# A change to a kernel

A Trainium2 kernel in Tile. Each change is traced through the code before it is run; then its result is given, and at the end why.

## The inputs

From the reference program:

~~~python
D_MODEL = 1024
BATCH = 1
SEQ = 512
DEPTH = 1
DEC_BATCH = 1
DEC_SEQ = 2048
PAST_LEN = 128
N_HEADS = 8
QK_NOPE = 64
QK_ROPE = 32
V_DIM = 64
Q_RANK = 256
KV_RANK = 128
ATTN_W = N_HEADS * V_DIM
Q_BLOCK = 128
ROPE_THETA = 10000.0
SSM_W = D_MODEL // 2
SSM_GROUP = 16
SSM_GROUPS = SSM_W // SSM_GROUP
SSM_STATE = 64
N_DIR = 2
DT_MIN = 1e-3
DT_MAX = 1e-1
IN_W = Q_RANK + KV_RANK + QK_ROPE + SSM_W
MIX_W = ATTN_W + SSM_W
D_FF = 4 * D_MODEL
EPS = 1e-6
kernel_name = "hymba_s5_mla_encoder"
_first_inputs = setup_inputs
_narrow_inputs = setup_inputs
~~~

The reference program's inputs, by name, type and shape:

~~~text
x_prompt: float32 [1, 512, 1024]
x_sample: float32 [1, 2048, 1024]
norm1_g: float32 [1, 1024]
w_in: float32 [1, 1024, 928]
q_norm_g: float32 [1, 256]
w_uq: float32 [1, 256, 768]
kv_norm_g: float32 [1, 128]
w_ukv: float32 [1, 128, 1024]
lam_re: float32 [1, 2, 32, 64]
lam_im: float32 [1, 2, 32, 64]
log_dt: float32 [1, 2, 32]
b_re: float32 [1, 2, 32, 64, 16]
b_im: float32 [1, 2, 32, 64, 16]
c_re: float32 [1, 2, 32, 16, 64]
c_im: float32 [1, 2, 32, 16, 64]
d_skip: float32 [1, 512]
w_glu: float32 [1, 512, 512]
b_glu: float32 [1, 512]
attn_out_g: float32 [1, 512]
ssm_out_g: float32 [1, 512]
w_out: float32 [1, 1024, 1024]
norm2_g: float32 [1, 1024]
w_mlp1: float32 [1, 1024, 4096]
w_mlp2: float32 [1, 4096, 1024]
final_g: float32 [1024]
~~~

## The kernel

This version passes the check below. Parts that the changes do not touch are left out, as marked.

~~~python
from contextlib import ExitStack
import numpy as np
import concourse.bass as bass
import concourse.tile as tile
from concourse import mybir
F32 = mybir.dt.float32
F32R = mybir.dt.float32r
AF = mybir.ActivationFunctionType
ALU = mybir.AluOpType
AX = mybir.AxisListType
PSUM = bass.MemoryType.PSUM
D = 1024
TP, TS = 512, 2048
T = TP + TS
NB = T // 512
H = 8
G = 32
EPS = 1e-6
SCALE = 1.0 / float(np.sqrt(96.0))
NJ = 322
FF = 4096
NG = 2
ENG = mybir.EngineType
ATT_COST = 1.2
PRE_COST = 1.28
WAIT = 3
DVE_SUM = (2, 4)
POOL_X = ()
GLU_AT = 20
MX = 3
HB = 10
SSM_COST = 8.5
R_COST = 5.2
Q_COST = 1.0
MANUAL = (ENG.PE, ENG.Activation, ENG.DVE, ENG.Pool, ENG.SP)
def order(n):
    return np.arange(n).reshape(n // 8, 8).T.reshape(-1)
def result(gen):
    while True:
        try:
            next(gen)
        except StopIteration as e:
            return e.value
class Weights:
    DMA, HI, LO = 6, 4, 3
    def __init__(self, build, pool, raw_pool, srcs):
        self.build, self.pool, self.raw_pool, self.srcs = build, pool, raw_pool, srcs
        self.raw, self.tiles = {}, {}
        self.n = [0, 0, 0]
        self.clock = self.used = 0
    def load(self, upto):
        while self.n[0] < min(upto, len(self.srcs)):
            raw = self.raw_pool.tile([128, 4, 128], F32, tag="wr", name="wr")
            self.build.dma(raw, self.srcs[self.n[0]][0])
            self.raw[self.n[0]] = raw
            self.n[0] += 1
    def cast(self, upto):
        while self.n[1] < min(upto, len(self.srcs)):
            i = self.n[1]
            self.load(i + 1)
            wh = self.pool.tile([128, 4, 128], F32R, tag="wh", name="wh")
            wl = self.pool.tile([128, 4, 128], F32R, tag="wl", name="wl")
            self.build.hi(wh, self.raw[i])
            self.tiles[i] = (wh, wl)
            self.n[1] += 1
    def rest(self, upto):
        while self.n[2] < min(upto, len(self.srcs)):
            i = self.n[2]
            self.cast(i + 1)
            wh, wl = self.tiles[i]
            self.build.lo(wl, self.raw.pop(i), wh, self.srcs[i][1])
            self.n[2] += 1
    def tick(self):
        c = self.clock
        if c % 1 == 0:
            self.rest(int(c) + self.LO)
        else:
            self.cast(int(c) + self.HI)
            self.load(int(c) + self.DMA)
        self.clock += 0.5
    def take(self):
        self.rest(self.used + 1)
        self.used += 1
        return self.tiles.pop(self.used - 1)
class Build:
    def __init__(self, tc, ins, outs):
        self.tc, self.nc, self.i, self.o = tc, tc.nc, ins, outs
    def dma(self, out, in_):
        self.nc.sync.dma_start(out=out, in_=in_)
    def hi(self, out, in_, **kw):
        self.nc.scalar.activation(out, in_, AF.Copy, **kw)
    def lo(self, out, in_, hi, eng=None):
        (eng or self.nc.vector).tensor_tensor(out, in_, hi.bitcast(F32), ALU.subtract)
    def mm3(self, ps, wh, wl, xh, xl, start=True, stop=True):
        mm = self.nc.tensor.matmul
        mm(ps, wh, xh, start=start, stop=False)
        mm(ps, wh, xl, start=False, stop=False)
        mm(ps, wl, xh, start=False, stop=stop)
    def pool(self, es, side, name, bufs, psum=False):
        kw = {"space": PSUM} if psum else {}
        return es.enter_context(self.tc.tile_pool(name=name, bufs=bufs, side=side, **kw))
    def constants(self, pool):
        nc = self.nc
        self.ones = pool.tile([128, 128], F32, name="ones")
        nc.vector.memset(self.ones, 1.0)
        self.ident = pool.tile([128, 128], F32, name="ident")
        self.dma(self.ident, self.i["ident"])
        self.mhalf = pool.tile([128, 1], F32, name="mhalf")
        nc.vector.memset(self.mhalf, -0.5)
        self.gains = pool.tile([128, 36], F32, name="gains")
# ... lines 111 to 114 left out
    def rstd(self, sq, dim, ps_pool, sp, ptag):
        nc = self.nc
        n = sq.shape[-1] // 128
        st = ps_pool.tile([128, n], F32, tag=ptag, name="stat")
        for j in range(n):
            nc.tensor.matmul(st[:, j:j + 1], sq[:, 128 * j:128 * j + 128], self.ones[:, 0:1], start=True, stop=True)
        c = sp.tile([128, n], F32, tag="stcol", name="stcol")
        nc.vector.tensor_scalar(c, st, 1.0 / dim, EPS, ALU.mult, ALU.add)
        yield
        nc.gpsimd.tensor_tensor(c, c, self.mhalf[:, 0:1].to_broadcast([128, n]), ALU.pow)
        yield
        yield
        r = ps_pool.tile([128, 128 * n], F32, tag=ptag, name="rstd")
        for j in range(n):
            nc.tensor.matmul(r[:, 128 * j:128 * j + 128], c[:, j:j + 1].to_broadcast([128, 128]), self.ident,
                             start=True, stop=True)
        return r
    def load_w(self, pool, raw_pool, name, nk, cols, step, gains=None):
        wh = pool.tile([128, nk, cols], F32R, name=name + "h")
        wl = pool.tile([128, nk, cols], F32R, name=name + "l")
        for k in range(0, nk, step):
            raw = raw_pool.tile([128, step, cols], F32, tag="wraw", name="wraw")
            self.dma(raw, self.i[name][:, k:k + step])
            if gains is None:
                self.hi(wh[:, k:k + step], raw)
                self.lo(wl[:, k:k + step], raw, wh[:, k:k + step])
                continue
            for j in range(step):
                g = gains[:, k + j:k + j + 1]
                self.hi(wh[:, k + j], raw[:, j], scale=g)
                self.nc.vector.scalar_tensor_tensor(wl[:, k + j], raw[:, j], g, wh[:, k + j].bitcast(F32),
                                                    ALU.mult, ALU.subtract)
        return wh, wl
    def ssum(self, x, n, sp, tag):
        nc = self.nc
        w = x.shape[-1]
        sq = sp.tile([128, n, w], F32, tag=tag, name=tag)
        for k in range(n):
            nc.scalar.activation(sq[:, k], x[:, k], AF.Square)
        m = n
        while m > 1:
            m //= 2
            nc.gpsimd.tensor_tensor(sq[:, 0:m], sq[:, 0:m], sq[:, m:2 * m], ALU.add)
        return sq[:, 0]
    def project_in(self, es, name, tiles, nt, xbufs, hbufs, stats, cost):
        nc = self.nc
        S = "right"
# ... lines 162 to 173 left out
        for t0 in range(0, T, nt):
# ... lines 175 to 177 left out
            if stats:
                x = xr.tile([128, 8, nt], F32, tag="x", name="x")
# ... lines 180 to 182 left out
            else:
                xs = []
                for k in range(0, 8, 2):
                    x = xr.tile([128, 2, nt], F32, tag="x", name="x")
                    self.dma(x, self.i["xT"][:, k:k + 2, t0:t0 + nt])
                    xs += [x[:, 0], x[:, 1]]
            for k in range(8):
                h_ = xp.tile([128, nt], F32R, tag="xh", name="xh")
                l_ = xp.tile([128, nt], F32R, tag="xl", name="xl")
# ... lines 192 to 195 left out
            if stats:
                acc = sp.tile([128, nt], F32, tag="acc", name="acc", bufs=2)
                add = nc.vector if b in DVE_SUM else nc.gpsimd
                for k in range(8):
                    sq = acc if k == 0 else sp.tile([128, nt], F32, tag="sq", name="sq", bufs=4)
# ... lines 201 to 205 left out
            todo = [(c0, mm, store, pm.tile([128, nt], F32, tag="mm", name="mm")) for c0, mm, store in tiles[:nps]]
# ... lines 207 to 210 left out
            for c0, mm, store in tiles[nps:]:
                ps = pm.tile([128, nt], F32, tag="mm", name="mm")
# ... lines 213 to 216 left out
            for c0, mm, store, ps in todo:
                o = op.tile([128, nt], F32, tag="o", name="o")
# ... lines 219 to 221 left out
    def store_u(self, m):
        def store(t0, o):
            if t0 < TP:
                d = self.uT[m][:, t0 // 64:(t0 + o.shape[1]) // 64, 0:64]
                j = 64
            else:
                d = self.uT[m][:, (t0 - TP) // 256:(t0 - TP + o.shape[1]) // 256, 64:320]
                j = 256
            self.dma(d, o.rearrange("p (t j) -> p t j", j=j))
        return store
    def store_c(self, m, mm):
        def store(t0, o):
            c = t0 % 512
            self.dma(self.cT[t0 // 512][m, 0:mm, c:c + o.shape[1]], o)
        return store
    def phase_qkv(self, es):
        tc, nc = self.tc, self.nc
        S = "right"
        wp = self.pool(es, S, "a3w", 1)
        rp = self.pool(es, S, "a3r", 1)
        sp = self.pool(es, S, "a3s", 1)
# ... lines 243 to 247 left out
        def norm_split(src, n, gains, dim, tag):
            c = sp.tile([128, n, 512], F32, tag="c" + tag, name="c" + tag)
            self.dma(c, src.rearrange("m p t -> p m t"))
            sq = self.ssum(c, n, sp, "sq")
            r = result(self.rstd(sq, dim, pm, sp, "mm"))
            ch = sp.tile([128, n, 512], F32R, tag="ch" + tag, name="ch" + tag)
            cl = sp.tile([128, n, 512], F32R, tag="cl" + tag, name="cl" + tag)
            for k in range(n):
                nc.vector.scalar_tensor_tensor(c[:, k], c[:, k], gains[:, k:k + 1], r, ALU.mult, ALU.mult)
                self.hi(ch[:, k], c[:, k])
                self.lo(cl[:, k], c[:, k], ch[:, k])
            return ch, cl
        def put(ps, store):
            o = op.tile([128, 2, 512], F32R, tag="qk", name="qk")
            self.hi(o[:, 0], ps)
            self.lo(o[:, 1], ps, o[:, 0])
            store(o.bitcast(F32))
        for b in range(NB):
            tok = slice(b * 512, (b + 1) * 512)
            cq_t = sp.tile([128, 512], F32, tag="cos", name="cos")
            sn_t = sp.tile([128, 512], F32, tag="sin", name="sin")
            sk_t = sp.tile([64, 512], F32, tag="sik", name="sik")
# ... lines 270 to 274 left out
            kr = sp.tile([64, 512], F32, tag="kr", name="kr")
            self.dma(kr, self.cT[b][3, 0:64])
            t1 = sp.tile([32, 512], F32, tag="t1", name="t1")
            t2 = sp.tile([32, 512], F32, tag="t2", name="t2")
            nc.vector.tensor_tensor(t1, kr[0:32], cq_t[0:32], ALU.mult)
            nc.vector.tensor_tensor(t2, kr[32:64], sk_t[32:64], ALU.mult)
            nc.vector.tensor_tensor(t1, t1, t2, ALU.add)
            ko = op.tile([32, 2, 512], F32R, tag="qk", name="kro")
            self.hi(ko[:, 0], t1)
# ... lines 284 to 286 left out
            for m in range(4):
                ps = pm.tile([128, 512], F32, tag="mm", name="mm")
                self.mm3(ps, kvh[:, 0, cols(m)], kvl[:, 0, cols(m)], ckh[:, 0], ckl[:, 0])
                def store(o, m=m):
                    self.dma(self.Ks[b][2 * m:2 * m + 2], o)
                put(ps, store)
                yield 1.2 * Q_COST
            for t in range(4):
                ps = pm.tile([128, 512], F32, tag="mm", name="mm")
                tt = slice(t * 128, (t + 1) * 128)
                self.mm3(ps, ckh[:, 0, tt], ckl[:, 0, tt], kvh[:, 0, 512:], kvl[:, 0, 512:])
                vo = op.tile([128, 4, 4, 64], F32R, tag="qk", name="vo")
                pv = ps.rearrange("p (a e d) -> p a e d", a=4, e=2)
                self.hi(vo[:, :, 1:3], pv)
                self.lo(vo[:, :, 0:4:3], pv, vo[:, :, 1:3])
                self.dma(self.Vs[b][t], vo.rearrange("p a (e s) d -> p (a e) (s d)", e=2).bitcast(F32))
                yield 1.2 * Q_COST
            rp_ = []
            for m in (4, 5, 0, 1, 2, 3):
                ps = pm.tile([128, 512], F32, tag="mm", name="mm")
                for k in range(2):
                    self.mm3(ps, uqh[:, k, cols(m)], uql[:, k, cols(m)], cqh[:, k], cql[:, k], k == 0, k == 1)
                if m < 4:
                    def store(o, m=m):
                        self.dma(self.Qs[b][2 * m:2 * m + 2, 0:64], o)
                    put(ps, store)
                else:
                    c_ = sp.tile([128, 512], F32, tag=f"rc{m}", name=f"rc{m}")
                    s_ = sp.tile([128, 512], F32, tag=f"rs{m}", name=f"rs{m}")
                    nc.vector.tensor_tensor(c_, ps, cq_t, ALU.mult)
                    nc.vector.tensor_tensor(s_, ps, sn_t, ALU.mult)
                    rp_.append((c_, s_))
                    if m == 5:
# ... lines 320 to 322 left out
                        for r_, c_ in ((0, c1), (1, c2)):
                            def store(o, r_=r_):
                                self.dma(self.Qs[b][:, 64 + 16 * r_:80 + 16 * r_], o)
                            put(c_, store)
                yield 2.0 * Q_COST
    def cmul(self, outr, outi, ar, ai, br, bi, t, engs, conj=False):
        e1, e2 = engs
        t1, t2 = t
        e1.tensor_tensor(t1, ar, br, ALU.mult)
        e2.tensor_tensor(t2, ai, bi, ALU.mult)
        e1.tensor_tensor(outr, t1, t2, ALU.add if conj else ALU.subtract)
        e2.tensor_tensor(t1, ai, br, ALU.mult)
        e1.tensor_tensor(t2, ar, bi, ALU.mult)
        e2.tensor_tensor(outi, t1, t2, ALU.subtract if conj else ALU.add)
    def ssm_prep(self, kp, tp):
        nc = self.nc
        V, S = nc.vector, nc.scalar
        def t32(name, pool=tp, n=32):
            return pool.tile([128, n], F32, name=name)
        par = tp.tile([128, 3, 32], F32, name="par")
# ... lines 343 to 366 left out
        P = tp.tile([128, 2, 32, 9], F32, name="P")
        tm = tp.tile([128, 2, 32, 16], F32, name="tm")
# ... lines 369 to 380 left out
        e8 = tp.tile([128, 2, 32], F32, name="e8")
# ... lines 382 to 390 left out
        self.r8 = kp.tile([128, 32], F32, name="r8")
# ... lines 392 to 394 left out
        self.pin = kp.tile([128, 2, 32, 8], F32, name="pin")
        pw = tp.tile([128, 2, 32, 8], F32, name="pw")
# ... lines 397 to 400 left out
        self.pout = kp.tile([128, 2, 32, 8], F32, name="pout")
# ... lines 402 to 411 left out
        bf = tp.tile([128, 2, 32], F32, name="bf")
# ... lines 413 to 415 left out
        B = tp.tile([128, 2, 32, 16], F32, name="B")
        self.dma(B, self.i["Bm"])
        self.bb = kp.tile([128, 2, 32, 16], F32, name="bb")
# ... lines 419 to 421 left out
        self.C = kp.tile([128, 2, 32, 16], F32, name="C")
        self.dma(self.C, self.i["Cm"])
        self.nCi = kp.tile([128, 32, 16], F32, name="nCi")
        V.tensor_scalar(self.nCi, self.C[:, 1], -1.0, None, ALU.mult)
        self.Cz = kp.tile([128, 2, 32, 2, 16], F32, name="Cz")
# ... lines 427 to 431 left out
        self.Dc = kp.tile([128, 32], F32, name="Dc")
        self.dma(self.Dc, self.i["Dm"])
        self.mask = kp.tile([128, NJ], F32, name="mask")
        self.dma(self.mask, self.i["mask"])
        self.Es = kp.tile([128, 2, 32, 32], F32, name="Es")
        self.Ek = kp.tile([128, 4, 3, 32], F32, name="Ek")
        E, te = self.Es, tp.tile([128, 2, 32, 16], F32, name="te")
        st_ = tp.tile([128, 2, 32], F32, name="step")
# ... lines 440 to 444 left out
        while w < 512:
# ... lines 446 to 453 left out
            t1, nx = t32("sqe"), tp.tile([128, 2, 32], F32, tag="nx", name="nx")
# ... lines 455 to 461 left out
    def ssm(self, es):
        tc, nc = self.tc, self.nc
        V, S, GP = nc.vector, nc.scalar, nc.gpsimd
        L = "left"
# ... lines 466 to 471 left out
        NU = 2
        Ub = [bp.tile([128, NJ], F32, name=f"U{n}") for n in range(NU)]
# ... lines 474 to 476 left out
        def prep(gb):
            gs = slice(NG * gb, NG * gb + NG)
            shp = [128, NG, 8, 16]
            tm = bp.tile([128, 2, NG, 8, 16], F32, tag="tm", name="tm")
            bh = lambda x: x.unsqueeze(3).to_broadcast(shp)
            bt = lambda x: x.unsqueeze(2).to_broadcast(shp)
            M = bp.tile([128, 2, NG, 8, 16], F32, tag="M", name="M")
            self.cmul(M[:, 0], M[:, 1], bh(self.pin[:, 0, gs]), bh(self.pin[:, 1, gs]),
                      bt(self.bb[:, 0, gs]), bt(self.bb[:, 1, gs]), (tm[:, 0], tm[:, 1]), (GP, GP))
            O = bp.tile([128, 2, NG, 8, 16], F32, tag="O", name="O")
# ... lines 487 to 495 left out
            Oh = wp.tile([128, 2, NG, 128], F32R, tag="Oh", name="Oh")
            Ol = wp.tile([128, 2, NG, 128], F32R, tag="Ol", name="Ol")
# ... lines 498 to 500 left out
            dd = bp.tile([128, NG, 16], F32, tag="dd", name="dd")
            V.tensor_tensor(dd, self.ident[:, 0:16].unsqueeze(1).to_broadcast([128, NG, 16]),
                            self.Dc[:, gs].unsqueeze(2).to_broadcast([128, NG, 16]), ALU.mult)
            ws = bp.tile([128, NG, 2, 16], F32, tag="ws", name="ws")
            kw = ps_y.tile([128, NG, 2, 16], F32, tag="y", name="kw")
# ... lines 506 to 514 left out
            W = self.Wd[gb]
# ... lines 516 to 519 left out
            Tr = bp.tile([128, NG, 128], F32, tag="Tr", name="Tr")
# ... lines 521 to 524 left out
            Th = wp.tile([128, NG, 128], F32R, tag="Th", name="Th")
            Tl = wp.tile([128, NG, 128], F32R, tag="Tl", name="Tl")
            self.hi(Th, Tr)
            self.lo(Tl, Tr, Th, GP)
            Mh = wp.tile([128, 2, NG, 128], F32R, tag="Mh", name="Mh")
            Ml = wp.tile([128, 2, NG, 128], F32R, tag="Ml", name="Ml")
            tr = ps_y.tile([128, 2, NG, 128], F32, tag="y", name="tr")
# ... lines 532 to 537 left out
        def front(gg):
            U = Ub[gg % NU]
# ... lines 540 to 543 left out
            Uh = gp.tile([128, NJ], F32R, tag="Uh", name="Uh")
            Ul = gp.tile([128, NJ], F32R, tag="Ul", name="Ul")
            self.hi(Uh, U)
            self.lo(Ul, U, Uh, GP)
            E = gp.tile([128, 3, NJ], F32, tag="E", name="E")
            GP.tensor_copy(E[:, 0:2, 0:32], self.Es[:, :, gg])
            te = bp.tile([128, 2, 2, 128], F32, tag="te", name="te")
# ... lines 551 to 558 left out
            dec = ps_d.tile([128, NJ], F32, tag="dec", name="dec")
            S.activation(dec, self.mask, AF.Copy, scale=self.r8[:, gg:gg + 1])
            return Uh, Ul, E, dec
        def core(gg, ws, fr):
# ... lines 563 to 567 left out
            St = ps_s.tile([128, 2, 512], F32, tag="S", name="S")
# ... lines 569 to 571 left out
            r1 = gp.tile([128, 2, NJ], F32, tag="r1", name="r1")
# ... lines 573 to 587 left out
            x1 = gp.tile([128, 2, NJ], F32, tag="x1", name="x1", bufs=1)
# ... lines 589 to 591 left out
            Xh = gp.tile([128, 2, NJ], F32R, tag="Xh", name="Xh")
            Xl = gp.tile([128, 2, NJ], F32R, tag="Xl", name="Xl")
            self.hi(Xh, Yv)
            self.lo(Xl, Yv, Xh)
            yp = ps_y.tile([128, NJ], F32, tag="y", name="yp")
# ... lines 597 to 599 left out
            ge = gp.tile([128, NJ], F32, tag="ge", name="ge")
# ... lines 601 to 616 left out
    def load_glu(self, k):
        self.dma(self.w_raw, self.i["w_glu"][:, k])
        self.hi(self.w_glu[0][:, k], self.w_raw)
        self.lo(self.w_glu[1][:, k], self.w_raw, self.w_glu[0][:, k])
    def glu(self, es, wp):
        tc, nc = self.tc, self.nc
        L = "left"
        gp = self.pool(es, L, "gg", 2)
        op = self.pool(es, L, "go", 2)
        pm = self.pool(es, L, "gps", 2, True)
        wh, wl = self.w_glu
        bg = wp.tile([128, 2, 4], F32, name="bg")
        self.dma(bg[:, 0], self.i["b_glu"])
        nc.vector.tensor_scalar(bg[:, 1], bg[:, 0], 0.5, None, ALU.mult)
        for b in range(NB):
            g = gp.tile([128, 4, 512], F32, tag="g", name="g")
            gv = g.rearrange("p m (t j) -> p m t j", j=(64 if b == 0 else 256))
            for m in range(4):
                if b == 0:
                    self.dma(gv[:, m], self.gT[m, :, ::-1, 0:64])
                else:
                    self.dma(gv[:, m], self.gT[m, :, 9 - 2 * b:7 - 2 * b if b < 4 else None:-1, 65:321])
            gh = gp.tile([128, 4, 512], F32R, tag="gh", name="gh")
            gl = gp.tile([128, 4, 512], F32R, tag="gl", name="gl")
            self.hi(gh, g)
            self.lo(gl, g, gh)
            for m in range(4):
                c = slice(128 * m, 128 * m + 128)
                ps = pm.tile([128, 512], F32, tag="mm", name="mm")
                for k in range(4):
                    self.mm3(ps, wh[:, k, c], wl[:, k, c], gh[:, k], gl[:, k], k == 0, k == 3)
                th = op.tile([128, 512], F32, tag="th", name="th")
                nc.scalar.activation(th, ps, AF.Tanh, scale=0.5, bias=bg[:, 1, m:m + 1])
                nc.vector.tensor_scalar(th, th, 0.5, 0.5, ALU.mult, ALU.add)
                so = op.tile([128, 512], F32, tag="so", name="so")
                nc.vector.tensor_tensor(so, th, g[:, m], ALU.mult)
                self.dma(self.sT[b][:, m], so)
                yield 2.6
    def attention(self, es):
        tc, nc = self.tc, self.nc
        V, S, GP, PE = nc.vector, nc.scalar, nc.gpsimd, nc.tensor
        R = "right"
        cp = self.pool(es, R, "tc", 1)
        qp = self.pool(es, R, "tq", 2)
        pp = self.pool(es, R, "tp", 4)
        ep = self.pool(es, R, "te", 1)
# ... lines 663 to 665 left out
        Vt = [cp.tile([128, 16, 3, 64], F32R, name=f"V{n}") for n in range(2)]
        Kt = [cp.tile([97, 4, 2, 512], F32R, name=f"K{n}") for n in range(2)]
        onesel = cp.tile([128, 2, 128], F32, name="onesel")
        for e in range(2):
# ... lines 670 to 672 left out
            V.tensor_copy(Kt[e][96:97, :, 0], self.ones[96:97, 0:1].unsqueeze(2).to_broadcast([1, 4, 512]))
        prompt = [[(h, 0, h // 2, 1) for h in hs] for hs in ((0, 2), (4, 6), (1, 3), (5, 7))]
        sample = [[(h, b, 0, 4) for b in qb] for qb in ((1, 2), (3, 4)) for h in range(H)]
        def load_q(job):
            q = qp.tile([97, 2, 2, 512], F32R, tag="q", name="q")
            (h, b, _, n), (h2, b2, _, _) = job
            src = self.Qs[b:b2 + 1, h] if n > 1 else self.Qs[b, h:h2 + 1:2]
            self.dma(q[0:96].bitcast(F32), src.rearrange("b p c j -> p b c j"))
            return q
        def load_k(e, k, r):
            self.dma(Kt[e][0:64].bitcast(F32), k.rearrange("b p c j -> p b c j"))
            self.dma(Kt[e][64:96].bitcast(F32), r.rearrange("b p c j -> p b c j"))
        def load_v(e, v):
            self.dma(Vt[e][:, :, e:e + 2].bitcast(F32), v.rearrange("b t p d -> p (b t) d"))
        def load(job):
            h = job[0][0]
            load_k(h % 2, self.Ks[1:5, h], self.Kr[1:5])
            return load_q(job)
        def load_vs(job):
            h = job[0][0]
            load_v(h % 2, self.Vs[1:5, :, :, h])
        def maxpass(job, q):
            mx = ep.tile([128, 8, 4], F32, tag="mx", name="mx")
            nc_ = job[0][3]
            for i in range(8):
                h, _, c0, _ = job[i // 4]
                for c in range(nc_):
                    if st["alone"] and (i + c) % MX:
                        ps = ps_s.tile([128, 512], F32, tag="s", name="m")
                    else:
                        ps = ps_m.tile([128, 512], F32, tag="m", name="m")
                    PE.matmul(ps, q[0:96, i // 4, 0, i % 4 * 128:i % 4 * 128 + 128],
                              Kt[h % 2][0:96, c0 + c, 0], start=True, stop=True)
                    V.tensor_reduce(mx[:, i, c:c + 1], ps, AX.X, ALU.max)
                    yield
            if nc_ > 1:
                m1 = ep.tile([128, 8], F32, tag="m1", name="m1")
                V.tensor_reduce(m1, mx, AX.X, ALU.max)
            else:
                m1 = mx[:, :, 0]
            yield
            ps = ps_m.tile([128, 512], F32, tag="m", name="mt")
            PE.transpose(ps[0:8, 0:128], m1, self.ident)
            nm = ep.tile([8, 128], F32R, tag="nm", name="nm")
            S.activation(nm, ps[0:8, 0:128], AF.Copy, scale=-1.0)
            for i in range(2):
                self.dma(q[96:97, i, 0].bitcast(F32), nm[4 * i:4 * i + 4].bitcast(F32))
            yield
        class Half:
            def __init__(self, key, q, i):
                self.h, self.b, self.c0, slots = key
                self.e, self.q, self.n = self.h % 2, q[:, i], 4 * slots
                self.prev = self.acc = self.A = None
        late, ready = [], []
        st = {"n": 0, "open": None, "fin": None, "free": -1, "done": 0, "alone": False}
        def tick(a=None, i=0):
            st["n"] += 1
            n = st["n"]
            if a is not None:
                k, q = Kt[a.e], a.q
                b, ks = a.c0 + i // 4, slice(i % 4 * 128, i % 4 * 128 + 128)
                ps = ps_s.tile([128, 512], F32, tag="s", name="s")
                PE.matmul(ps, k[0:96, b, 1, ks], q[0:96, 0], start=True, stop=False)
                PE.matmul(ps, k[0:96, b, 0, ks], q[0:96, 1], start=False, stop=False)
                PE.matmul(ps, k[0:97, b, 0, ks], q[0:97, 0], start=False, stop=True)
                ph = pp.tile([128, 512], F32R, tag="ph", name="ph")
                pl = pp.tile([128, 512], F32R, tag="pl", name="pl")
                S.activation(ps, ps, AF.Exp, scale=SCALE)
                self.hi(ph, ps)
            yield
            if st["fin"] is not None:
                finish(st["fin"])
                st["fin"], st["open"], st["free"] = None, None, n
            for _ in range(2):
                if not ready or ready[0][0] >= n:
                    break
                _, o, j, h_, l_ = ready[0]
                if st["open"] is not o:
                    if st["open"] is not None or st["free"] >= n:
                        break
                    st["open"] = o
                    o.A = ps_a.tile([128, 512], F32, tag="A", name="A")
                    o.B = ps_a.tile([128, 512], F32, tag="B", name="B")
                ready.pop(0)
                v, t = Vt[o.e], 4 * o.c0 + j
                vb = v[:, t, 0:2] if o.e else v[:, t, 1:3]
                PE.matmul(o.A, v[:, t, o.e:o.e + 2].rearrange("p a d -> p (a d)"), h_,
                          start=(j == 0), stop=(j == o.n - 1))
                PE.matmul(o.B, vb.rearrange("p a d -> p (a d)"), l_, start=(j == 0), stop=False)
                if j == o.n - 1:
                    st["fin"] = o
                    break
            while late:
                o, j, ps_, h_, l_ = late.pop(0)
                self.lo(l_, ps_, h_)
                if j == 0:
                    o.prev = h_
                elif j == 1:
                    o.acc = ep.tile([128, 512], F32, tag="acc", name="acc", bufs=2)
                    GP.tensor_tensor(o.acc, o.prev.bitcast(F32), h_.bitcast(F32), ALU.add)
                else:
                    GP.tensor_tensor(o.acc, o.acc, h_.bitcast(F32), ALU.add)
                ready.append((n, o, j, h_, l_))
            if a is not None:
                late.append((a, i, ps, ph, pl))
        def finish(a):
# ... lines 779 to 782 left out
            al = ep.tile([128, 512], F32, tag="al", name="al")
            bt = ep.tile([128, 512], F32, tag="bt", name="bt")
# ... lines 785 to 793 left out
        def flush():
            while late or ready or st["fin"] is not None:
                result(tick())
                yield 0.6
        def run(job, q, nx, nq, late_v, begin):
            n, done = 8 * job[0][3], 0
            mp = maxpass(nx, nq) if nx else None
            n_max = 2 + 8 * nx[0][3] if nx else 0
            halves = [Half(key, q, i) for i, key in enumerate(job)]
            st["alone"] = not begin
            for s in range(n):
                if s == 6 and late_v:
                    load_vs(nx)
                t = tick(halves[s * 2 // n], s % (n // 2))
                for x in (0.5, 1):
                    next(t, None)
                    while mp and done * (n - 2 - begin) < n_max * (s + x - begin):
                        next(mp, None)
                        done += 1
                    yield ATT_COST / 2
            st["alone"] = True
            for _ in mp or ():
                pass
            st["alone"] = False
        for e in range(2):
            load_k(e, self.Ks[0, e::2], self.Kr[0:1].to_broadcast([4, 32, 2, 512]))
            if e == 0:
                qs = {0: load_q(prompt[0])}
            self.dma(Vt[e].rearrange("p (h t) s d -> p h t s d", h=4)[:, :, :, e:e + 2].bitcast(F32),
                     self.Vs[0, :, :, e::2].rearrange("t p h d -> p h t d"))
        jobs = prompt + sample
        np_ = len(prompt)
        result(maxpass(jobs[0], qs[0]))
        for j, job in enumerate(jobs):
            if j == np_:
                yield "manual"
            nx = jobs[j + 1] if j + 1 < len(jobs) else None
            big = nx and j + 1 >= np_
            if nx:
                qs[j + 1] = load(nx) if big else load_q(nx)
            yield from run(job, qs.pop(j), nx, qs.get(j + 1), big, 5 if j >= np_ else 0)
        yield from flush()
    def split(self, dst_h, dst_l, src, eng=None):
        self.hi(dst_h, src)
        self.lo(dst_l, src, dst_h, eng)
    def norm(self, xs, dim, pp):
        acc = self.mt.tile([128, 512], F32, tag="acc", name="acc", bufs=1)
        for k, x in enumerate(xs):
            self.add_square(acc, x, k)
            yield
        yield
        return (yield from self.rstd(acc, dim, pp, self.mt, "p"))
    def add_square(self, acc, x, k):
        if k == 0:
            self.nc.scalar.activation(acc, x, AF.Square)
            return
        t = self.mt.tile([128, 512], F32, tag="sq", name="sq", bufs=2)
        self.nc.scalar.activation(t, x, AF.Square)
        self.nc.gpsimd.tensor_tensor(acc, acc, t, ALU.add)
    def mlp_pre(self, b, hx, pp, wo):
        nc = self.nc
        V, S, GP = nc.vector, nc.scalar, nc.gpsimd
        tok = slice(b * 512, (b + 1) * 512)
        x = hx.tile([128, 8, 512], F32, tag="xa", name="xa")
        h = hx.tile([128, 8, 512], F32R, tag="h", name="h")
        l = hx.tile([128, 8, 512], F32R, tag="l", name="l")
        cs = self.mt.tile([128, 8, 4], F32, tag="cs", name="cs", bufs=1)
# ... lines 861 to 864 left out
        for _ in range(WAIT if b < 2 else 10):
# ... lines 866 to 870 left out
        def scale(ks, r):
            prev = None
            for k in ks:
                V.scalar_tensor_tensor(x[:, k], x[:, k], self.gm[:, k:k + 1], r, ALU.mult, ALU.mult)
                self.hi(h[:, k], x[:, k])
                if prev is not None:
                    self.lo(l[:, prev], x[:, prev], h[:, prev])
                prev = k
                yield
            self.lo(l[:, prev], x[:, prev], h[:, prev])
        def rows():
            for k in range(4):
                rr = self.mt.tile([128, 512], F32, tag="rr", name="rr", bufs=2)
                for e in range(2):
                    self.dma(rr[64 * e:64 * e + 64], dr[2 * k + e:2 * k + e + 1].to_broadcast([64, 512]))
                yield rr
        rs = rows()
# ... lines 888 to 900 left out
        acc = self.mt.tile([128, 512], F32, tag="acc", name="acc", bufs=1)
        for m in range(8):
            ps = pp.tile([128, 512], F32, tag="p", name="ps")
# ... lines 904 to 917 left out
        h = hx.tile([128, 8, 512], F32R, tag="h", name="h")
        l = hx.tile([128, 8, 512], F32R, tag="l", name="l")
        prev = None
        for k in range(8):
            t = self.mt.tile([128, 512], F32, tag="sq", name="t", bufs=2)
# ... lines 923 to 927 left out
    def mlp(self, b, side):
        nc = self.nc
        V, S, GP = nc.vector, nc.scalar, nc.gpsimd
# ... lines 931 to 933 left out
        def step():
            nonlocal todo
            for f in later.pop(0) if later else ():
                f()
            self.ws.tick()
            if todo is None:
                todo = side()
            if todo is not None:
                next(todo, None)
        def hidden():
            ps = self.mp.tile([128, 512], F32, tag="p", name="ps")
# ... lines 945 to 952 left out
            t = self.mt.tile([128, 512], F32, tag="t", name="t", bufs=2)
            zh = self.mz.tile([128, 512], F32R, tag="zh", name="zh")
            zl = self.mz.tile([128, 512], F32R, tag="zl", name="zl")
# ... lines 956 to 959 left out
        def project(zs, final):
            for m0 in (0, 4):
                ws = [self.ws.take() for _ in range(2)]
                for m in range(4):
                    step()
                    ps = self.mp.tile([128, 512], F32, tag="p", name="ps")
                    for j, ((wh, wl), (zh, zl)) in enumerate(zip(ws, zs)):
                        self.mm3(ps, wh[:, m], wl[:, m], zh, zl, j == 0, j == 1)
                        yield 0.64
                    V.tensor_tensor(xa[:, m0 + m], ps, xa[:, m0 + m], ALU.add)
                    if final is not None:
                        self.add_square(final, xa[:, m0 + m], m0 + m)
# ... lines 972 to 980 left out
        acc = self.mt.tile([128, 512], F32, tag="acc", name="acc", bufs=1)
# ... lines 982 to 986 left out
    def mlp_tail(self, b, pp):
        xa = self.streams[b][2]
        yield
        r = yield from self.rstd(self.sq, D, pp, self.mt, "p")
        yield
        for k in range(8):
            self.nc.vector.scalar_tensor_tensor(xa[:, k], xa[:, k], self.gf[:, k:k + 1], r, ALU.mult, ALU.mult)
            if k % 2:
                self.dma(self.o["yT"][:, k - 1:k + 1, b * 512:(b + 1) * 512], xa[:, k - 1:k + 1])
            yield
    def w_list(self, kind):
        P, V = self.nc.gpsimd, self.nc.vector
        if kind == "out":
            return [(self.i["w_out"][m][:, k:k + 4], V) for m in range(8) for k in (4, 0)]
        out = []
        nf = FF // 128
        for f in range(nf):
            out += [(self.i["w1"][f][:, k:k + 4], V if f == 0 else P) for k in (0, 4)]
            if f % 2 == 0 and f or f == nf - 1:
                f0 = f - 1 if f == nf - 1 else f - 2
                out += [(self.i["w2"][f0 + j][:, k:k + 4], V) for k in (0, 4) for j in range(2)]
        return out
    def mlps(self):
        yield "manual"
        self.streams = {}
        with ExitStack() as es, ExitStack() as es_r:
            L = "left"
# ... lines 1014 to 1022 left out
            def costed(gen):
                for c in gen:
                    yield c or PRE_COST
# ... lines 1026 to 1035 left out
                def gen():
                    if b > 1:
                        yield from self.mlp_tail(b - 1, mp)
                        yield from (None for _ in range(40))
                    if b + 1 < NB:
                        yield from self.mlp_pre(b + 1, hr if b % 2 else hl, mp, wo)
# ... lines 1042 to 1066 left out
    def left(self, upto):
        with ExitStack() as gl:
            wp = self.pool(gl, "left", "gw", 1)
            self.w_glu = [wp.tile([128, 4, 512], F32R, name="w_glu" + c) for c in "hl"]
            self.w_raw = wp.tile([128, 512], F32, name="w_raw")
            with ExitStack() as keep:
                kp = self.pool(keep, "left", "sk", 1)
                self.rs1 = kp.tile([128, NB, 512], F32, name="rs1")
                with ExitStack() as es:
                    yield from self.ssm_prep(kp, self.pool(es, "left", "st", 1))
                yield "u01"
                with ExitStack() as es:
                    yield from self.ssm(es)
                yield "proj"
            self.flags.add("ssm")
            yield from self.glu(gl, wp)
        if upto < 4:
            return
        yield from self.mlps()
    def right(self, upto):
        u = [self.store_u(m) for m in range(4)]
        c = [self.store_c(m, mm) for m, mm in enumerate((128, 128, 128, 64))]
        with ExitStack() as es:
            yield from self.project_in(es, "w_u", [(0, 128, u[0]), (128, 128, u[1])], 512, 2, 10, True, 5.2)
        self.flags.add("u01")
        with ExitStack() as es:
            tiles = [(0, 128, u[2]), (128, 128, u[3]), (256, 128, c[0]), (384, 128, c[1]),
                     (512, 128, c[2]), (640, 64, c[3])]
            yield from self.project_in(es, "w_r", tiles, 256, 3, HB, False, R_COST)
        self.flags |= {"u23", "proj"}
        with ExitStack() as es:
            yield from self.phase_qkv(es)
        if upto < 3:
            return
        yield "ssm"
        with ExitStack() as es:
            yield from self.attention(es)
        self.flags.add("attend")
    def run(self, upto=99):
        self.scratch()
        self.flags = set()
        with ExitStack() as root:
            self.constants(self.pool(root, "left", "const", 1))
            threads = [self.left(upto), self.right(upto)]
            state = drive([[0.0, i, g, None] for i, g in enumerate(threads)], self.flags)
            if state:
                self.flags.add("manual")
                with self.tc.manual_schedule(engines=set(MANUAL)):
                    drive(state, self.flags)
def drive(state, flags):
    while state:
        ready = [s for s in state if s[3] is None or s[3] in flags]
# ... lines 1119 to 1135 left out
def layouts(inputs):
    f = {k: np.asarray(v) for k, v in inputs.items()}
    A = np.ascontiguousarray
# ... lines 1139 to 1144 left out
    kr = w[:, :, 384:416]
# ... lines 1146 to 1159 left out
    d["cosT"] = A(np.tile(cos, (8, 1)))
    d["sinT"] = A(np.tile(sin, (8, 1)))
# ... lines 1162 to 1182 left out
def finish(yT):
    y = np.asarray(yT).transpose(1, 0, 2).reshape(D, T).T
    outs = []
    for y_, n in ((y[:TP], TP), (y[TP:], TS)):
        o = np.empty((1, n, D), np.float32)
        o[0, order(n)] = y_
        outs.append(o)
    return tuple(outs)
def kernel(**inputs):
    import concourse.bacc as bacc
    from concourse.bass_utils import run_bass_kernel_spmd
    nc = bacc.Bacc("TRN2", target_bir_lowering=False, num_devices=1)
    arrays = layouts(inputs)
    ins = {k: nc.dram_tensor(k, v.shape, mybir.dt.from_np(v.dtype), kind="ExternalInput").ap()
           for k, v in arrays.items()}
    outs = {"yT": nc.dram_tensor("yT", (128, 8, T), F32, kind="ExternalOutput").ap()}
    with tile.TileContext(nc, schedule_with_timeline_sim=True) as tc:
        Build(tc, ins, outs).run()
    r = run_bass_kernel_spmd(nc, [arrays], core_ids=[0])
    return finish(r.results[0]["yT"])
~~~

## The check

Each version is built for the chip and then run in the instruction-level simulator with its race detector on. The run must end, and the outputs must be finite and agree with the reference within bounds. A version can fail by a data race, a semaphore race, a deadlock, NaN or inf, wrong values, a read of memory that it has not written, or a refusal by the build. The simulator fills memory that was never written with NaN and refuses most reads of bytes that still belong to an earlier tile. Tile gives a tile its slot at its first write; tiles of one tag take their slots in the order in which the code first writes them, while other ready work may be reordered; a deadlock over slots is found when the kernel is built.

## Change 1, to the kernel above

~~~diff
--- before.py
+++ after.py
@@ -27,6 +27,9 @@
 DVE_SUM = (2, 4)
 POOL_X = ()
 GLU_AT = 20
+GLU_LAG = 0.0
+QB = 1
+PT = 2
 MX = 3
 HB = 10
 SSM_COST = 8.5
@@ -246,21 +249,29 @@
         uqh, uql = self.load_w(wp, rp, "w_uq", 2, 768, 1)
         cols = lambda m: slice(m * 128, (m + 1) * 128)
         def norm_split(src, n, gains, dim, tag):
-            c = sp.tile([128, n, 512], F32, tag="c" + tag, name="c" + tag)
+            c = sp.tile([128, n, 512], F32, tag="c" + tag, name="c" + tag, bufs=QB)
             self.dma(c, src.rearrange("m p t -> p m t"))
             sq = self.ssum(c, n, sp, "sq")
             r = result(self.rstd(sq, dim, pm, sp, "mm"))
-            ch = sp.tile([128, n, 512], F32R, tag="ch" + tag, name="ch" + tag)
-            cl = sp.tile([128, n, 512], F32R, tag="cl" + tag, name="cl" + tag)
+            ch = sp.tile([128, n, 512], F32R, tag="ch" + tag, name="ch" + tag, bufs=QB)
+            cl = sp.tile([128, n, 512], F32R, tag="cl" + tag, name="cl" + tag, bufs=QB)
             for k in range(n):
                 nc.vector.scalar_tensor_tensor(c[:, k], c[:, k], gains[:, k:k + 1], r, ALU.mult, ALU.mult)
                 self.hi(ch[:, k], c[:, k])
                 self.lo(cl[:, k], c[:, k], ch[:, k])
             return ch, cl
-        def put(ps, store):
+        turn = [0]
+        def evac(ps):
+            turn[0] += 1
+            if turn[0] % PT:
+                return ps, nc.vector
+            o = op.tile([128, 512], F32, tag="ev", name="ev")
+            nc.scalar.activation(o, ps, AF.Copy)
+            return o, nc.gpsimd
+        def put(src, store):
             o = op.tile([128, 2, 512], F32R, tag="qk", name="qk")
-            self.hi(o[:, 0], ps)
-            self.lo(o[:, 1], ps, o[:, 0])
+            self.hi(o[:, 0], src[0])
+            self.lo(o[:, 1], src[0], o[:, 0], src[1])
             store(o.bitcast(F32))
         for b in range(NB):
             tok = slice(b * 512, (b + 1) * 512)
@@ -272,10 +283,10 @@
             self.dma(sk_t[32:64], self.i["sinK"][:, tok])
             ckh, ckl = norm_split(self.cT[b][2:3], 1, self.gkv, 128, "k")
             cqh, cql = norm_split(self.cT[b][0:2], 2, self.gq, 256, "q")
-            kr = sp.tile([64, 512], F32, tag="kr", name="kr")
+            kr = sp.tile([128, 512], F32, tag="rc5", name="kr")[0:64]
             self.dma(kr, self.cT[b][3, 0:64])
-            t1 = sp.tile([32, 512], F32, tag="t1", name="t1")
-            t2 = sp.tile([32, 512], F32, tag="t2", name="t2")
+            t1 = sp.tile([128, 512], F32, tag="rc4", name="t1")[0:32]
+            t2 = sp.tile([128, 512], F32, tag="rs4", name="t2")[0:32]
             nc.vector.tensor_tensor(t1, kr[0:32], cq_t[0:32], ALU.mult)
             nc.vector.tensor_tensor(t2, kr[32:64], sk_t[32:64], ALU.mult)
             nc.vector.tensor_tensor(t1, t1, t2, ALU.add)
@@ -289,16 +300,17 @@
                 self.mm3(ps, kvh[:, 0, cols(m)], kvl[:, 0, cols(m)], ckh[:, 0], ckl[:, 0])
                 def store(o, m=m):
                     self.dma(self.Ks[b][2 * m:2 * m + 2], o)
-                put(ps, store)
+                put(evac(ps), store)
                 yield 1.2 * Q_COST
             for t in range(4):
                 ps = pm.tile([128, 512], F32, tag="mm", name="mm")
                 tt = slice(t * 128, (t + 1) * 128)
                 self.mm3(ps, ckh[:, 0, tt], ckl[:, 0, tt], kvh[:, 0, 512:], kvl[:, 0, 512:])
                 vo = op.tile([128, 4, 4, 64], F32R, tag="qk", name="vo")
-                pv = ps.rearrange("p (a e d) -> p a e d", a=4, e=2)
+                pv, eng = evac(ps)
+                pv = pv.rearrange("p (a e d) -> p a e d", a=4, e=2)
                 self.hi(vo[:, :, 1:3], pv)
-                self.lo(vo[:, :, 0:4:3], pv, vo[:, :, 1:3])
+                self.lo(vo[:, :, 0:4:3], pv, vo[:, :, 1:3], eng)
                 self.dma(self.Vs[b][t], vo.rearrange("p a (e s) d -> p (a e) (s d)", e=2).bitcast(F32))
                 yield 1.2 * Q_COST
             rp_ = []
@@ -309,7 +321,7 @@
                 if m < 4:
                     def store(o, m=m):
                         self.dma(self.Qs[b][2 * m:2 * m + 2, 0:64], o)
-                    put(ps, store)
+                    put(evac(ps), store)
                 else:
                     c_ = sp.tile([128, 512], F32, tag=f"rc{m}", name=f"rc{m}")
                     s_ = sp.tile([128, 512], F32, tag=f"rs{m}", name=f"rs{m}")
@@ -323,7 +335,7 @@
                         for r_, c_ in ((0, c1), (1, c2)):
                             def store(o, r_=r_):
                                 self.dma(self.Qs[b][:, 64 + 16 * r_:80 + 16 * r_], o)
-                            put(c_, store)
+                            put((c_, nc.gpsimd), store)
                 yield 2.0 * Q_COST
     def cmul(self, outr, outi, ar, ai, br, bi, t, engs, conj=False):
         e1, e2 = engs
@@ -673,8 +685,8 @@
             V.tensor_copy(Kt[e][96:97, :, 0], self.ones[96:97, 0:1].unsqueeze(2).to_broadcast([1, 4, 512]))
         prompt = [[(h, 0, h // 2, 1) for h in hs] for hs in ((0, 2), (4, 6), (1, 3), (5, 7))]
         sample = [[(h, b, 0, 4) for b in qb] for qb in ((1, 2), (3, 4)) for h in range(H)]
-        def load_q(job):
-            q = qp.tile([97, 2, 2, 512], F32R, tag="q", name="q")
+        def load_q(job, pool=qp):
+            q = pool.tile([97, 2, 2, 512], F32R, tag="q", name="q")
             (h, b, _, n), (h2, b2, _, _) = job
             src = self.Qs[b:b2 + 1, h] if n > 1 else self.Qs[b, h:h2 + 1:2]
             self.dma(q[0:96].bitcast(F32), src.rearrange("b p c j -> p b c j"))
@@ -692,7 +704,7 @@
             h = job[0][0]
             load_v(h % 2, self.Vs[1:5, :, :, h])
         def maxpass(job, q):
-            mx = ep.tile([128, 8, 4], F32, tag="mx", name="mx")
+            mx = ep.tile([128, 8, 4], F32, tag="mx", name="mx", bufs=2)
             nc_ = job[0][3]
             for i in range(8):
                 h, _, c0, _ = job[i // 4]
@@ -706,14 +718,14 @@
                     V.tensor_reduce(mx[:, i, c:c + 1], ps, AX.X, ALU.max)
                     yield
             if nc_ > 1:
-                m1 = ep.tile([128, 8], F32, tag="m1", name="m1")
+                m1 = ep.tile([128, 8], F32, tag="m1", name="m1", bufs=2)
                 V.tensor_reduce(m1, mx, AX.X, ALU.max)
             else:
                 m1 = mx[:, :, 0]
             yield
             ps = ps_m.tile([128, 512], F32, tag="m", name="mt")
             PE.transpose(ps[0:8, 0:128], m1, self.ident)
-            nm = ep.tile([8, 128], F32R, tag="nm", name="nm")
+            nm = ep.tile([8, 128], F32R, tag="nm", name="nm", bufs=2)
             S.activation(nm, ps[0:8, 0:128], AF.Copy, scale=-1.0)
             for i in range(2):
                 self.dma(q[96:97, i, 0].bitcast(F32), nm[4 * i:4 * i + 4].bitcast(F32))
@@ -724,7 +736,7 @@
                 self.e, self.q, self.n = self.h % 2, q[:, i], 4 * slots
                 self.prev = self.acc = self.A = None
         late, ready = [], []
-        st = {"n": 0, "open": None, "fin": None, "free": -1, "done": 0, "alone": False}
+        st = {"n": 0, "open": None, "fin": None, "free": -1, "done": 0, "alone": False, "v": None}
         def tick(a=None, i=0):
             st["n"] += 1
             n = st["n"]
@@ -795,43 +807,58 @@
             while late or ready or st["fin"] is not None:
                 result(tick())
                 yield 0.6
-        def run(job, q, nx, nq, late_v, begin):
-            n, done = 8 * job[0][3], 0
-            mp = maxpass(nx, nq) if nx else None
-            n_max = 2 + 8 * nx[0][3] if nx else 0
+        def run(job, q, plan):
+            n = 8 * job[0][3]
+            done = [0] * len(plan)
             halves = [Half(key, q, i) for i, key in enumerate(job)]
-            st["alone"] = not begin
             for s in range(n):
-                if s == 6 and late_v:
-                    load_vs(nx)
+                if s == 6 and st["v"] is not None:
+                    load_vs(st["v"])
+                    st["v"] = None
                 t = tick(halves[s * 2 // n], s % (n // 2))
                 for x in (0.5, 1):
                     next(t, None)
-                    while mp and done * (n - 2 - begin) < n_max * (s + x - begin):
-                        next(mp, None)
-                        done += 1
+                    for i, (mp, total, s0, s1) in enumerate(plan):
+                        while done[i] < total and done[i] * (s1 - s0) < total * (s + x - s0):
+                            next(mp, None)
+                            done[i] += 1
                     yield ATT_COST / 2
-            st["alone"] = True
-            for _ in mp or ():
-                pass
-            st["alone"] = False
+        own = ExitStack()
+        pq = self.pool(own, R, "tpq", 2)
         for e in range(2):
             load_k(e, self.Ks[0, e::2], self.Kr[0:1].to_broadcast([4, 32, 2, 512]))
             if e == 0:
-                qs = {0: load_q(prompt[0])}
+                qs = {0: load_q(prompt[0], pq)}
             self.dma(Vt[e].rearrange("p (h t) s d -> p h t s d", h=4)[:, :, :, e:e + 2].bitcast(F32),
                      self.Vs[0, :, :, e::2].rearrange("t p h d -> p h t d"))
         jobs = prompt + sample
         np_ = len(prompt)
+        first = None
+        st["alone"] = True
         result(maxpass(jobs[0], qs[0]))
         for j, job in enumerate(jobs):
-            if j == np_:
-                yield "manual"
-            nx = jobs[j + 1] if j + 1 < len(jobs) else None
-            big = nx and j + 1 >= np_
-            if nx:
-                qs[j + 1] = load(nx) if big else load_q(nx)
-            yield from run(job, qs.pop(j), nx, qs.get(j + 1), big, 5 if j >= np_ else 0)
+            plan = []
+            if j < np_:
+                if j + 1 < np_:
+                    qs[j + 1] = load_q(jobs[j + 1], pq)
+                    plan.append((maxpass(jobs[j + 1], qs[j + 1]), 10, 0, 6))
+                if j == np_ - 2:
+                    qs[np_] = load(jobs[np_])
+                    first = maxpass(jobs[np_], qs[np_])
+                    st["v"] = jobs[np_]
+                    plan.append((first, 10, 2, 8))
+                elif j == np_ - 1:
+                    plan.append((first, 24, 0, 6))
+            else:
+                if j == np_:
+                    own.close()
+                    st["alone"] = False
+                    yield "manual"
+                if j + 1 < len(jobs):
+                    qs[j + 1] = load(jobs[j + 1])
+                    st["v"] = jobs[j + 1]
+                    plan.append((maxpass(jobs[j + 1], qs[j + 1]), 34, 5, 30))
+            yield from run(job, qs.pop(j), plan)
         yield from flush()
     def split(self, dst_h, dst_l, src, eng=None):
         self.hi(dst_h, src)
@@ -1071,7 +1098,6 @@
             self.w_raw = wp.tile([128, 512], F32, name="w_raw")
             with ExitStack() as keep:
                 kp = self.pool(keep, "left", "sk", 1)
-                self.rs1 = kp.tile([128, NB, 512], F32, name="rs1")
                 with ExitStack() as es:
                     yield from self.ssm_prep(kp, self.pool(es, "left", "st", 1))
                 yield "u01"
@@ -1079,6 +1105,7 @@
                     yield from self.ssm(es)
                 yield "proj"
             self.flags.add("ssm")
+            yield GLU_LAG
             yield from self.glu(gl, wp)
         if upto < 4:
             return
@@ -1086,14 +1113,16 @@
     def right(self, upto):
         u = [self.store_u(m) for m in range(4)]
         c = [self.store_c(m, mm) for m, mm in enumerate((128, 128, 128, 64))]
-        with ExitStack() as es:
-            yield from self.project_in(es, "w_u", [(0, 128, u[0]), (128, 128, u[1])], 512, 2, 10, True, 5.2)
-        self.flags.add("u01")
-        with ExitStack() as es:
-            tiles = [(0, 128, u[2]), (128, 128, u[3]), (256, 128, c[0]), (384, 128, c[1]),
-                     (512, 128, c[2]), (640, 64, c[3])]
-            yield from self.project_in(es, "w_r", tiles, 256, 3, HB, False, R_COST)
-        self.flags |= {"u23", "proj"}
+        with ExitStack() as keep:
+            self.rs1 = self.pool(keep, "right", "rs", 1).tile([128, NB, 512], F32, name="rs1")
+            with ExitStack() as es:
+                yield from self.project_in(es, "w_u", [(0, 128, u[0]), (128, 128, u[1])], 512, 2, 10, True, 5.2)
+            self.flags.add("u01")
+            with ExitStack() as es:
+                tiles = [(0, 128, u[2]), (128, 128, u[3]), (256, 128, c[0]), (384, 128, c[1]),
+                         (512, 128, c[2]), (640, 64, c[3])]
+                yield from self.project_in(es, "w_r", tiles, 256, 3, HB, False, R_COST)
+            self.flags |= {"u23", "proj"}
         with ExitStack() as es:
             yield from self.phase_qkv(es)
         if upto < 3:
~~~

### Trace

1. The hunks, in order.
   - Constants: `GLU_LAG = 0.0`, `QB = 1`, `PT = 2`.
   - `norm_split`: `bufs=QB` on the `c`, `ch` and `cl` tags.
   - New `evac`, with tag `ev` in `op`. `put` now takes a (source, engine) pair.
   - `kr`, `t1` and `t2` move to tags `rc5`, `rc4` and `rs4`.
   - K, V and Q evacuation goes through `evac`; the rope outputs use gpsimd for `lo`.
   - `load_q` gains a pool argument; `mx`, `m1` and `nm` get two buffers; `st` gains `"v"`.
   - `run` takes a `plan`; pool `tpq` is opened and closed by `own`; the prompt jobs are replanned.
   - `rs1` moves from pool `sk` (left) to pool `rs` (right); `yield GLU_LAG` is added.

2. `evac`. `turn[0]` goes 1, 2, 3, and so on. Odd values return `(ps, nc.vector)`; even values write `o` with a Copy on ScalarE and return `(o, nc.gpsimd)`. Does gpsimd ever meet PSUM, which the Trainium skill's PSUM page forbids? On even turns `lo` reads `o` and the hi half, both SBUF, and writes the `qk` tile, also SBUF. On odd turns the engine is vector, with a single PSUM input. Both pairings are legal. The fp32 copy changes no value, so hi and lo still sum to the same source.

3. The V path. `pv` becomes [128, 4, 2, 64]. The output `vo[:, :, 0:4:3]` has free dims 4, 2, 64, three in all. Gpsimd already runs three free dims in `cmul` with shape [128, NG, 8, 16], and already writes F32R in `self.lo(Tl, Tr, Th, GP)`. The middle half `vo[:, :, 1:3]` is written by `hi` before `lo` reads it, and all four `e` slots are filled before the DMA. Nothing is left unwritten.

4. `put((c_, nc.gpsimd), store)`. Are `c1` and `c2` in SBUF? Their derivation (three lines) is left out. The printed inputs are `c_` and `s_`, both `sp` tiles, and `sp` is opened without `psum`. The printed lines show no PSUM source. Every printed `put` call passes a pair; left-out lines cannot be checked.

5. Shared tags with one buffer in `sp`. In block b the order on `rc5` is `kr`, then `c_` at m=5, then `kr` of b+1. On `rc4` it is `t1`, `c_` at m=4, next `t1`; `rs4` is the same with `t2`. Can a tile wait for a later one? `kr` is last read in print by the two mults, before the K loop. `t1` feeds `ko` before m=4. `c_` of block b is last read by the rope `put` at m=5, before block b+1 begins. Every release precedes the next first write in code order, so there is no cycle. Partitions read (`kr[0:32]`, `kr[32:64]`, `t1`, `t2` at 0:32) are those written, and `kr[32:64]` starts in the same quadrant as `sk_t[32:64]`.

6. Q tiles. Prompt jobs 0 to 3 take `tpq` slots 0, 1, 0, 1. Job 2 loads at the start of run(1), after job 0's last score matmul; job 3 loads at the start of run(2), after job 1's. Sample jobs use `qp`: job 4 is loaded at j=2, job 5 at j=4, job 6 at j=5 once run(4) has been issued. Two slots suffice for each.

7. K tile overwritten early. `load(jobs[np_])` at j=2 has h=0, so it writes `Kt[0]`. Prompt heads are (0,2), (4,6), (1,3), (5,7). From j=2 on both halves have e=1, and `maxpass(jobs[3])` also reads `Kt[1]`. The last even reader is run(1), already issued. Row 96 is untouched because the load writes 0:96. The `Ks`, `Kr` and `Qs` sources were all stored by `phase_qkv`, which finishes before attention starts.

8. V tile overwritten early. `load_vs` now runs in run(2) at s=6 and writes `Vt[0]`. How late does job 1 read it? Scores of tick i are ready at i+1 and multiplied from i+2. Halves of four give last products at ticks 6, 10, 14 and 18; the last of job 1 is tick 18. Job 2 starts at tick 17, and s=6 is tick 23. The products of tick 18 are therefore issued before the load, and Tile orders the overwrite after them. Later readers up to job 4 use `Vt[1]`. For job 5, `st["v"]` is set at j=4 and loads `Vt[1]` at s=6, again past job 3's tail of two ticks.

9. Counts in `plan`. A prompt maxpass yields 8+1+1 = 10 times; a sample one yields 32+2 = 34.
   - (10, 0, 6): the tenth step needs 54 < 10(s+x), met at 5.5.
   - (10, 2, 8): it needs s+x > 7.4, met at 7.5; the maximum is 8.
   - (24, 0, 6): it needs 138 < 24(s+x), met at 6. The sum 10+24 = 34 covers the transpose and the `nm` DMA.
   - (34, 5, 30): 825 < 34(s+x-5) gives above 29.26, met at 29.5 of 32.
   
   Thus row 96 of every q is filled before that job's first tick reads `q[0:97, 0]`. Dropping the old drain loop loses nothing.

10. Two maxpasses interleave in run(2). `mx` first writes go job 0, 1, 2, 3, 4, slots 0, 1, 0, 1, 0. Job 2's `mx` is finished within run(1), so job 4's finds a slot while job 3's is live. `m1` is used by sample jobs only, one at a time, and `nm` has two slots. Each PSUM tile of a maxpass is created, written and read within one `next`, so interleaving adds no held bank. The depth of `ps_s` and `ps_m` is left out; `alone` was already true in the prompt runs, and only the very first maxpass newly draws from `ps_s`, when no tick tile is live.

11. `own.close()` occurs at j=4, after run(3) was issued. What is still done with the carried `late` and `ready` entries uses their `ph`, `pl` and `ps`, not q. `tpq` is the last printed pool on the right, so closing it first keeps stack order, and left's `mlps` opens nothing until after "manual".

12. Space. `tpq` adds 2 × 8 KiB. Right: V 24, K 32, onesel 1, `qp` 16, `pp` 16, `te` about 9, `tpq` 16, about 114 KiB. Left in glu: about 76 KiB. The sum of about 190 KiB is below the roughly 208 KiB usable, with a margin above 5 KiB. After "manual" only about 672 bytes are added by `mx`, `m1` and `nm`; the total there cannot be formed. In qkv, `ev` grows while 6 KiB of old tags and 10 KiB of `rs1` go away.

13. `rs1`. It is now created at right's first step, before both `project_in` calls, and freed after them. The name suggests a row statistic of the projection; its uses are in left-out lines, and no printed line of `ssm` or `mlp_pre` names it. In the projections the left+right sum is unchanged. `yield GLU_LAG` gives a number like other yields; `drive` is partly left out.

14. Weighing. No printed line yields a fault. The riskiest new access is the early overwrite of `Kt[0]` and `Vt[0]` at j=2, closed by the head order `((0, 2), (4, 6), (1, 3), (5, 7))` and by `if s == 6`. The remaining doubt is the unseen space total in the mlp phase and unseen uses of `rs1`. The forecast is a pass.

Verdict before the run: it passes the check (chance of passing: 86 in 100).

### Result

The version passed the check.

## Why change 1 passed

A near version deadlocked:

~~~text
DeadlockException: Deadlock detected!
Tile mx_7949 (needed by I-7952, InstTensorReduce from kernel.py::718) is waiting for a slot of tag 'mx' (without tag= or offset=, a tile's tag is its name) of pool 'te' (bufs=1); all of that tag's slots are held by mx_7882.
Tile m_8009 (needed by I-8010, InstMatmult from kernel.py::716) is waiting for a slot of tag 'm' (without tag= or offset=, a tile's tag is its name) of pool 'tpm' (bufs=1); all of that tag's slots are held by m_7950.
[cut]
~~~

From that version to this one:

~~~diff
--- before.py
+++ after.py
@@ -705,5 +705,5 @@
             load_v(h % 2, self.Vs[1:5, :, :, h])
         def maxpass(job, q):
-            mx = ep.tile([128, 8, 4], F32, tag="mx", name="mx")
+            mx = ep.tile([128, 8, 4], F32, tag="mx", name="mx", bufs=2)
             nc_ = job[0][3]
             for i in range(8):
@@ -719,5 +719,5 @@
                     yield
             if nc_ > 1:
-                m1 = ep.tile([128, 8], F32, tag="m1", name="m1")
+                m1 = ep.tile([128, 8], F32, tag="m1", name="m1", bufs=2)
                 V.tensor_reduce(m1, mx, AX.X, ALU.max)
             else:
@@ -726,5 +726,5 @@
             ps = ps_m.tile([128, 512], F32, tag="m", name="mt")
             PE.transpose(ps[0:8, 0:128], m1, self.ident)
-            nm = ep.tile([8, 128], F32R, tag="nm", name="nm")
+            nm = ep.tile([8, 128], F32R, tag="nm", name="nm", bufs=2)
             S.activation(nm, ps[0:8, 0:128], AF.Copy, scale=-1.0)
             for i in range(2):
~~~

The easiest place to break was the third prompt job (j=2), where `plan` holds two live `maxpass` generators: the fourth prompt job's, `10, 0, 6`, and the first sample job's, `10, 2, 8`. At s+x = 2.5 the first takes its fifth of ten steps, then the second takes its first step and writes its own `mx`. The earlier `mx` is still needed, since `m1 = mx[:, :, 0]` feeds the transpose only on its tenth step.

`name="mx", bufs=2` gives each pass a slot. The near version lacked it. There `mx_7949`, needed by an `InstTensorReduce`, waits for the slot held by `mx_7882`. `m_7950` holds the only `m` slot, so `m_8009` cannot be written. Likely `m_7950` awaits that blocked reduce, and the older pass cannot reach the transpose that would free its `mx`; the message does not name the job of each tile.

The deciding rule comes from the check's text and the message: a first write needs a free slot of its tag. The three-line edit also doubles `m1` and `nm`, but the printed part of the message names neither, and no run shows the effect of `mx` alone. The build found the cycle, so no program existed.

On a chip. No chip run of this version is shown, and a pass in the simulator leaves that open.

The trace in hindsight. The forecast was right. Step 10 decided it: it saw "Two maxpasses interleave in run(2)" and gave the new `mx` its own slot. It did not say what one slot would do, and step 14 ranked the early overwrite of `Kt[0]` and `Vt[0]` as riskier. The recounts hold: last products at ticks 6, 10, 14 and 18, the V load before tick 23, the final plan steps at 5.5, 7.5, 6 and 29.5, and 672 bytes. Steps 4, 10, 12 and 13 rested partly on left-out lines: `c1` and `c2`, the PSUM depths, the space totals and the uses of `rs1`. The pass settles those for the build and simulator; the near version's message shows one slot for `m`.

To carry over. When a change lets two generators that share single-buffer tags run interleaved, find the step at which the second first writes each tag and the step at which the first last reads it, and count slots for the overlap, including the PSUM tile whose reader would be blocked.
